# A change to a kernel

A Trainium2 kernel in Tile. Each change is traced through the code before it is run; then its result is given, and at the end why.

## The inputs

From the reference program:

~~~python
D_MODEL = 1024
BATCH = 1
SEQ = 256
DEPTH = 2
N_MEM = 256
N_MIXERS = 2
D_MIX = D_MODEL
ML_HEADS = 4
ML_HEAD_DIM = 192
ML_WIDTH = ML_HEADS * ML_HEAD_DIM
ML_CHUNK = 64
RG_WIDTH = 768
RG_BLOCKS = 8
RG_BLOCK_DIM = RG_WIDTH // RG_BLOCKS
RG_CONV = 4
RG_C = 8.0
XA_HEADS = 4
XA_HEAD_DIM = 64
XA_WIDTH = XA_HEADS * XA_HEAD_DIM
PEER_HEADS = 8
PEER_KEYS = 128
PEER_EXPERTS = PEER_KEYS * PEER_KEYS
PEER_HALF = 128
PEER_QDIM = 2 * PEER_HALF
PEER_TOPK = 16
PEER_TOK_BLOCK = 128
DN_ALPHA = (2 * DEPTH) ** 0.25
DN_BETA = (8 * DEPTH) ** -0.25
LN_EPS = 1e-5
N_A = (DEPTH + 1) // 2
N_B = DEPTH // 2
ML_IN = 4 * ML_WIDTH + 2 * ML_HEADS + XA_WIDTH
RG_IN = 2 * RG_WIDTH + XA_WIDTH
kernel_name = "hybrid_mlstm_rglru_peer_deepnorm"
~~~

The reference program's inputs, by name, type and shape:

~~~text
x: float32 [1, 256, 1024]
mem: float32 [1, 256, 1024]
mlstm_w_in: float32 [1, 1024, 3336]
mlstm_b_gates: float32 [1, 8]
mlstm_norm_g: float32 [1, 768]
rglru_w_in: float32 [1, 1024, 1792]
rglru_conv_w: float32 [1, 4, 768]
rglru_conv_b: float32 [1, 768]
rglru_w_a: float32 [1, 8, 96, 96]
rglru_b_a: float32 [1, 768]
rglru_w_x: float32 [1, 8, 96, 96]
rglru_b_x: float32 [1, 768]
rglru_lam: float32 [1, 768]
xattn_w_kv: float32 [2, 1024, 512]
w_out: float32 [2, 1024, 1024]
ln1_g: float32 [2, 1024]
ln1_b: float32 [2, 1024]
peer_w_q: float32 [2, 1024, 2048]
peer_subkeys: float32 [2, 2, 128, 128]
peer_u: float32 [2, 16384, 1024]
peer_v: float32 [2, 16384, 1024]
ln2_g: float32 [2, 1024]
ln2_b: float32 [2, 1024]
~~~

## The kernel

This version passes the check below. Parts that the changes do not touch are left out, as marked.

~~~python
import math
from contextlib import ExitStack
import concourse.bass as bass
import concourse.tile as tile
from concourse import mybir
F32 = mybir.dt.float32
F32R = mybir.dt.float32r
F16 = mybir.dt.float16
I32 = mybir.dt.int32
U32 = mybir.dt.uint32
AF = mybir.ActivationFunctionType
ALU = mybir.AluOpType
AX = mybir.AxisListType
PSUM = bass.MemoryType.PSUM
DRAM = bass.MemoryType.DRAM
P = 128
D = 1024
T = 256
DT = 8
ALPHA = 4.0 ** 0.25
EPS = 1e-5
GSCALE = 32768.0
N0 = 48
NS = T // 4
NH = P - N0
NEG = -1.0e30
SENT = -3.0e38
# ... lines 28 to 42 stand in the diff
EXTRA = 3
MIX_COLS = 0
GAP = 64
CAND = [(0, 1, 16, 0), (1, 1, 8, 16), (2, 1, 5, 24), (3, 1, 4, 29), (4, 1, 3, 33), (5, 3, 2, 36), (8, 8, 1, 42)]
NCAND = 50
ROWS = [(16, 16), (24, 8), (29, 5), (33, 4), (36, 3), (38, 2), (40, 2), (42, 2)]
TAIL0 = 42
LO, HI, ALL = slice(0, 64), slice(64, 128), slice(0, 128)
def value_order(kept):
    short = list(range(B_BEG)) + list(range(A_END, COLS))
    both = list(range(B_BEG, A_END))
    cols, n, ns = [], COLS, len(short)
    for k in range(n):
        more = (k + 1) * ns // n > k * ns // n
        cols.append((short if more else both).pop(0))
    dense = list(range(NJ, P))
    head, mid, tail = dense[:LEAD], dense[LEAD:-kept], dense[-kept:]
    out = [(c, None) for c in head]
    n, nd = len(mid) + COLS, len(mid)
    for k in range(n):
        if (k + 1) * nd // n > k * nd // n:
            out.append((mid.pop(0), None))
        else:
            out.append((None, cols.pop(0)))
    return out + [(c, None) for c in tail]
def blocks(col):
    return (0, 1) if col is None or B_BEG <= col < A_END else (0,) if col < B_BEG else (1,)
KMAP = [[(0, 0, ALL)], [(0, 1, LO), (1, 1, HI)], [(1, 0, ALL)], [(2, 0, ALL)], [(2, 1, LO), (3, 1, HI)], [(3, 0, ALL)]]
class Trunk:
    def __init__(self, ctx, tc, A, out):
        self.ctx, self.tc, self.nc, self.A, self.out = ctx, tc, tc.nc, A, out
        pool = lambda name, bufs=1, **k: ctx.enter_context(tc.tile_pool(name=name, bufs=bufs, **k))
        self.xp = pool("xp")
        self.const = pool("const")
        self.raw = pool("raw", RAW_BUFS)
        self.hl = pool("hl", HL_BUFS)
        self.small = pool("small", 2)
        self.ps = pool("ps", 8, space=PSUM)
        self.rows = pool("rows", 1, space=DRAM).tile([1 + NJ * P, T], F32, name="rows")
# ... lines 82 to 88 stand in the diff
        self.kept = {}
        self.loaded, self.split = {}, {}
    def bank(self):
        return self.ps.tile([P, 512], F32, name="bank")
    def copy(self, dst, src, scale=1.0):
        self.flip = not self.flip
        if self.flip:
            self.nc.scalar.activation(dst, src, AF.Copy, scale=scale)
        elif scale == 1.0:
            self.nc.vector.tensor_copy(dst, src)
        else:
            self.nc.vector.tensor_scalar(dst, src, scale, None, op0=ALU.mult)
    def add(self, ap, n, dest=None, keep=None, cuts=1):
        self.items.append((ap, n, dest, keep, [slice(i * n // cuts, (i + 1) * n // cuts) for i in range(cuts)]))
    def pump(self, upto):
        nc = self.nc
        upto = min(upto, len(self.items))
        while self.n_split < upto:
            i = self.n_split
            self.load(i + 1)
            ap, n, dest, keep, cuts = self.items[i]
            r, home = self.loaded.pop(i)
            self.n_split += 1
            if keep is not None:
                self.kept[keep] = r
                continue
            if type(dest) is int:
                h, l = self.extra[dest]
            elif dest is None:
                h = self.hl.tile([P, D], F32R, name="wH")[:, :n]
                l = self.hl.tile([P, D], F32R, name="wL")[:, :n]
            else:
                h, l = dest()
            for c in cuts:
                (nc.vector.tensor_copy if self.cast_dve else nc.scalar.copy)(h[:, c], r[:, c])
            k = n if getattr(dest, "pool", False) else min(n, self.pool_cols)
            if len(cuts) > 1:
                for c in cuts:
                    e = (nc.vector, nc.gpsimd)[c.start > 0]
                    e.tensor_sub(l[:, c], r[:, c], h[:, c].bitcast(F32))
                k = n
            elif k and self.chained:
                nc.vector.tensor_sub(l[:, k:], r[:, k:], h[:, k:].bitcast(F32))
                k += 2
                nc.gpsimd.tensor_sub(l[:, :k], r[:, :k], h[:, :k].bitcast(F32))
                k = n
            elif k:
                nc.gpsimd.tensor_sub(l[:, :k], r[:, :k], h[:, :k].bitcast(F32))
            if k < n:
                nc.vector.tensor_sub(l[:, k:], r[:, k:], h[:, k:].bitcast(F32))
            self.split[i] = (h, l)
            if home is None:
                self.n_flight -= 1
            else:
                self.slots.append(home)
            self.load(len(self.items))
    def load(self, upto):
        while self.n_load < upto:
            ap, n, _, _, cuts = self.items[self.n_load]
# ... lines 148 to 161 stand in the diff
                    self.nc.sync.dma_start(r[:, c], ap[:, c])
            self.loaded[self.n_load] = r, home
            self.n_load += 1
# ... lines 165 to 170 stand in the diff
            self.n_flight -= 1
        self.load(len(self.items))
    def next(self, ahead=HL_BUFS):
        while callable(self.items[self.n_got][2]) or self.items[self.n_got][3] is not None:
            self.pump(self.n_got + 1)
            self.split.pop(self.n_got, None)
            self.n_got += 1
        i = self.n_got
        self.pump(i + ahead)
        self.n_got += 1
        self.tick()
        return self.split.pop(i)
    def beside(self, gen):
        self.sides.append(gen)
    def tick(self):
        for g in list(self.sides):
            if next(g, self) is self:
                self.sides.remove(g)
    def finish_sides(self):
        while self.sides:
            self.tick()
    pool_cols = MIX_COLS
    chained = False
    cast_dve = False
    def mm3(self, out, sH, sL, mH, mL, start, stop):
        mm = self.nc.tensor.matmul
        mm(out, sH, mH, start=start, stop=False, skip_group_check=True)
        mm(out, sH, mL, start=False, stop=False, skip_group_check=True)
        mm(out, sL, mH, start=False, stop=stop, skip_group_check=True)
    def proj_t(self, ntile, mov):
        mH, mL = mov
        banks = [self.bank() for _ in range((ntile + 1) // 2)]
        for dt in range(DT):
            h, l = self.next()
            for j in range(ntile):
                c = slice(j * P, (j + 1) * P)
                self.mm3(banks[j // 2][:, (j % 2) * T:(j % 2 + 1) * T], h[:, c], l[:, c],
                         mH[:, dt, :], mL[:, dt, :], dt == 0 and j % 2 == 0, dt == DT - 1)
        return banks
    def proj_n(self, splits, stat, order=range(DT), tail=0, hook=(-1, None)):
        sH, sL = stat
        parts = [splits, (512, 256, 256) if tail else splits]
        banks = [[self.bank() for _ in p] for p in parts]
        late = []
        def products(tt, k, late):
            t = slice(tt * P, (tt + 1) * P)
            w = parts[tt][k]
            c0 = sum(parts[tt][:k])
            for n_, dt_, (h, l) in late:
                self.mm3(banks[tt][k][:, :w], sH[:, dt_, t], sL[:, dt_, t], h[:, c0:c0 + w], l[:, c0:c0 + w],
                         n_ == 0, n_ == last[tt])
        last = (DT - 1, DT - 1 - HL_BUFS if tail else DT - 1)
        for n, dt in enumerate(order):
            if n == hook[0]:
# ... lines 225 to 228 left out
            if tail and n + 1 == DT:
                break
# ... lines 231 to 251 left out
    def idle(self, n):
        b = self.bank()
        for _ in range(n):
# ... lines 255 to 258 left out
    def constants(self):
        nc, A, c = self.nc, self.A, self.const
# ... lines 261 to 280 left out
    def norm(self, y, last, early, fill=False):
        nc, x = self.nc, self.x
        fine = early or last
        while "b" not in self.kept:
# ... lines 285 to 291 left out
        def add(tt, k):
            if fine and tt and k:
                q0, n = 1 + k, 1
            else:
                q0, n = 2 * k, 2
            xs = x[:, tt, q0 * Q:(q0 + n) * Q]
            nc.vector.scalar_tensor_tensor(xs, xs, ALPHA, y[tt][k][:, :n * Q], op0=ALU.mult, op1=ALU.add)
            return tt, q0, n
# ... lines 300 to 341 left out
        if last:
# ... lines 343 to 359 left out
        if early:
# ... lines 361 to 367 left out
        scale_beside(0, 1 if early else 2)
        if early:
# ... lines 370 to 372 left out
        self.pool_cols = D
        self.pump(self.n_got + 2 + (2 if early else 1))
        self.pool_cols = MIX_COLS
        if early:
# ... lines 377 to 380 left out
        if early:
# ... lines 382 to 402 left out
        def rest():
# ... lines 404 to 409 left out
        self.beside(rest())
# ... lines 411 to 436 left out
    def xattn_scores(self, w, xqT):
# ... lines 438 to 448 left out
        def softmax():
            for i, s in enumerate(banks):
# ... lines 451 to 494 left out
    def mlstm_layer(self):
        nc, tc, A = self.nc, self.tc, self.A
        with ExitStack() as ctx:
# ... lines 498 to 508 left out
            nc.sync.dma_start(bg, A["b_gates"])
# ... lines 510 to 531 left out
            nc.sync.dma_start(self.cp, A["rg_par"])
# ... lines 533 to 580 left out
            def keys(t0, t1):
                for tl in range(t0, t1):
                    src = kg[tl // 2][:, (tl % 2) * T:(tl % 2 + 1) * T]
                    for h, part, rows in KMAP[tl]:
                        nc.scalar.activation(kT[rows, h, part, :], src[rows], AF.Copy, scale=192.0 ** -0.5)
# ... lines 586 to 588 left out
            ap = A["norm_g"]
            nc.sync.dma_start(ng, bass.AP(tensor=ap.tensor, offset=ap.offset, ap=[[0, P], [1, 768]]))
            nc.sync.dma_start(self.x, A["x"])
# ... lines 592 to 607 left out
            for h in range(4):
                parts = [(part, tl) for tl in range(6) for hh, part, _ in KMAP[tl] if hh == h]
                S = self.bank()
                for n, (part, tl) in enumerate(parts):
                    self.fp32(S[:, 0:T], kT[:, h, part, 0:P], qT[:, tl, :], n == 0, n == 1)
                for n, (part, tl) in enumerate(parts):
# ... lines 614 to 633 left out
            def head_norm():
# ... lines 635 to 637 left out
                sc = w.tile([P, 2, 4], F32, name="sc")
# ... lines 639 to 653 left out
                nc.vector.tensor_mul(sc, r2, dn)
                yield
                for h in range(4):
                    for tt in range(2):
                        nc.vector.tensor_scalar(hn[:, tt, h * 192:(h + 1) * 192], nb[h][:, tt, :192],
                                                mv[:, tt, h, 0:1], sc[:, tt, h:h + 1],
# ... lines 660 to 662 left out
                nc.scalar.activation(sc[:, 0, 0:1], sc[:, 0, 0:1], AF.Sigmoid)
# ... lines 664 to 684 left out
    def rglru_layer(self):
        nc, tc, A = self.nc, self.tc, self.A
        with ExitStack() as ctx:
# ... lines 688 to 695 left out
            nc.scalar.dma_start(wb, A["rg_blk"])
# ... lines 697 to 735 left out
            self.tick()
            self.cast_dve = True
            self.pump(self.n_got + 2)
            self.pool_cols = D
            self.pump(self.n_got + 3 + EXTRA)
            self.pool_cols = MIX_COLS
# ... lines 742 to 763 left out
            for co in range(6):
# ... lines 765 to 770 left out
                for z in range(2):
                    for n, ci in enumerate(cis):
# ... lines 773 to 782 left out
            last = self.xattn_out(1)
            scan(0)
            self.split_to(*last, dve)
# ... lines 786 to 792 left out
            self.pool_cols = D
            self.proj_n((512, 512), (self.mixH, self.mixL), (6, 7, 0, 1, 2, 3, 4, 5), HL_BUFS + 1,
                        (3, lambda: (scan(2), mixed(2, dve))))
    def top16(self, *lanes):
        nc = self.nc
        for step in range(5):
            for src, val, idx, t in lanes:
                if step == 0:
                    nc.vector.max(val[:, 0:8], src)
                elif step == 1:
                    nc.vector.max_index(idx[:, 0:8], val[:, 0:8], src)
                elif step == 2:
                    nc.vector.match_replace(t, val[:, 0:8], src, SENT)
                elif step == 3:
# ... lines 807 to 824 left out
    def routing(self, w, tt):
        nc = self.nc
        sv, si, tmp = self.sv[tt], self.si[tt], self.tmp
        self.pool_cols = D
# ... lines 829 to 832 left out
        for n, (a0, na, nb, o) in enumerate(CAND):
# ... lines 834 to 843 left out
        self.pool_cols = 0
# ... lines 845 to 854 left out
        nc.vector.tensor_tensor(ge[:, 0], self.edge, ff.unsqueeze(1).to_broadcast([P, 8, P]), op=ALU.is_le)
        nc.vector.tensor_scalar(over, ff, -float(TAIL0), 0.0, op0=ALU.add, op1=ALU.max)
# ... lines 857 to 880 left out
        nc.vector.scalar_tensor_tensor(ei, ef[:, 0], float(SKEW), ef[:, 1], op0=ALU.mult, op1=ALU.add)
# ... lines 882 to 910 left out
        nc.vector.tensor_tensor(flat(oh[:, 0:2]), two.rearrange("p z (q e t) -> p z q e t", q=2, t=2), pairs(self.gT[:, j]), op=ALU.mult)
        return oh
    def u_step(self):
        g = self.bank()
        h, l = self.next()
        for dt in range(DT):
            c = slice(dt * P, (dt + 1) * P)
            self.mm3(g[:, :T], h[:, c], l[:, c], self.xH[:, dt, :], self.xL[:, dt, :], dt == 0, dt == DT - 1)
        return g[:, :T]
    def finish(self, lo, hi, j, g, wp):
        nc = self.nc
        t0 = 4 * j
        lead = g is None
        if not lead:
            self.gated(hi, j, t0, g)
        wv = wp.rearrange("p (t e) -> p e t", t=4)
        ts = slice(t0, t0 + 4)
        n = j if lead else j + 1
        if n < NH:
            nc.scalar.activation(hi[:, n:, ts], wv[:, N0 + n:, :], AF.Copy, scale=1.0 / GSCALE)
        nc.vector.scalar_tensor_tensor(lo[:, :, ts], wv[:, :N0, :], 1.0 / GSCALE, lo[:, :, ts],
                                       op0=ALU.mult, op1=ALU.mult)
        nc.vector.scalar_tensor_tensor(hi[:, :n, ts], wv[:, N0:N0 + n, :], 1.0 / GSCALE,
                                       hi[:, :n, ts], op0=ALU.mult, op1=ALU.mult)
    def gated(self, hi, j, t0, g):
        nc = self.nc
        gl = g
        nc.scalar.activation(hi[:, j, t0:], gl[:, t0:], AF.Gelu)
        if t0:
            nc.scalar.activation(gl[:, :t0], gl[:, :t0], AF.Gelu)
            nc.vector.tensor_mul(hi[:, j, :t0], hi[:, j, :t0], gl[:, :t0])
    def part_of(self, c, n, tt):
        src = self.lo[:, c:c + n] if c < N0 else self.hi[:, c - N0:c - N0 + n]
        return src[:, :, tt * P:(tt + 1) * P]
    def dump(self, c, n, tt):
        rows = self.rows
        o = rows.offset + (1 + c * P) * T + tt * P
        self.nc.scalar.dma_start(bass.AP(tensor=rows.tensor, offset=o, ap=[[T, P], [P * T, n], [1, P]]),
                                 self.part_of(c, n, tt))
    def used(self, c, tt):
        self.nc.scalar.activation(self.junk, self.part_of(c, 1, tt)[:, 0], AF.Abs,
                                  accum_out=self.marks[:, tt, c:c + 1])
    def lists(self, layer):
        nc = self.nc
        words = self.lo.rearrange("p a b -> p (a b)")
        at = [0]
        def take(*shape, dt=F32):
            n = math.prod(shape)
            w = n if dt is not F16 else (n + 1) // 2
            v = words[:, at[0]:at[0] + w]
            at[0] += w
            assert at[0] <= 16 * T
            v = v if dt is F32 else v.bitcast(dt)
            if len(shape) == 2:
# ... lines 965 to 974 stand in the diff
        ones = take(OVER)
        aj, kM = take(NJ), take(NJ)
        kA, kB = [take(NJ) for _ in range(2)], [take(NJ) for _ in range(2)]
        R = take(NR)
        ids, id2 = take(NR), take(NR)
        sc, pos, ok, w0 = take(OVER), take(OVER), take(2), take(2)
        slot, W = take(OVER, dt=F16), take(OVER, 2, dt=F16)
# ... lines 982 to 988 stand in the diff
                nc.gpsimd.iota(ji, pattern=[[1, P]], base=0, channel_multiplier=-1)
                nc.gpsimd.iota(pi, pattern=[[1, NJ]], base=1, channel_multiplier=0)
                nc.gpsimd.iota(qi, pattern=[[1, 1]], base=1, channel_multiplier=1)
                nc.gpsimd.memset(one, 1.0)
                nc.gpsimd.memset(ones, 1.0)
            yield 1.25
        ts(tri, ji, 0.0, None, op0=ALU.is_gt)
        nc.vector.tensor_copy(jv, pi)
        nc.vector.tensor_copy(one1, qi)
        ts(pc, one1, -float(P), None, op0=ALU.add)
        stt(aj, mA, 0.0, jv, op0=ALU.is_gt, op1=ALU.mult)
        yield 1.0
        while not self.marked:
            yield None
        stt(kM, mB, 0.0, aj, op0=ALU.is_gt, op1=ALU.mult)
        stt(kB[0], mB, 0.0, jv, op0=ALU.is_gt, op1=ALU.mult)
# ... lines 1005 to 1024 stand in the diff
        yield None
        b = self.bank()
        low, tot = b[:, :OVER + 1], b[:, 32:33 + OVER]
        for o, w in ((low, tri), (tot, one)):
            nc.tensor.matmul(o, w, pr[:, :OVER + 1], start=True, stop=True, skip_group_check=True)
        nc.vector.tensor_copy(W[:, :, 0], R[:, O0:rest])
        ts(W[:, :, 1], pr[:, :OVER], one1, None, op0=ALU.mult)
        ts(pos, pr[:, :OVER], -BIG, BIG, op0=ALU.mult, op1=ALU.add)
        ts(ids, R, float(P), pc, op0=ALU.mult, op1=ALU.add)
# ... lines 1034 to 1050 stand in the diff
        for h in range(2):
            r = slice(h * OVER // 2, (h + 1) * OVER // 2)
            full = [P, OVER // 2, P]
            tt_(Q[:, r], self.iota2[:, :, 0].unsqueeze(1).to_broadcast(full),
                slot[:, r].unsqueeze(2).to_broadcast(full), op=ALU.is_equal)
        yield 3.0
        yield None
        yield None
        p = self.bank()[:, :2]
        for r in range(OVER):
            nc.tensor.matmul(p, Q[:, r], W[:, r], start=r == 0, stop=r == OVER - 1, skip_group_check=True)
        yield None
        yield None
        ts(w0, p, float(P), -float(P), op0=ALU.mult, op1=ALU.add)
        nc.vector.tensor_add(w0[:, 0:1], w0[:, 0:1], p[:, 1:2])
        ts(w0[:, 0:1], w0[:, 0:1], 0.0, ok[:, 0:1], op0=ALU.max, op1=ALU.mult)
        c = A_END - 1
        nc.vector.tensor_copy(crow[:, c:c + 1], w0[:, 0:1])
        ts(vrow[:, c:c + 1], w0[:, 0:1], 1.0, off, op0=ALU.max, op1=ALU.add)
        yield 0.8
    def dense(self, layer, go, words, y):
        nc, tc, rows = self.nc, self.tc, self.rows
        PEng, SPng = mybir.EngineType.PE, mybir.EngineType.SP
        rv = nc.values_load(go[0:1, 0:1], engines=[PEng, SPng], min_val=0, max_val=1)
        with tc.If(rv < 1):
            v, c = words[:, :512], words[:, 512:512 + T]
            for j in range(NJ):
                nc.sync.dma_start(c, rows[1 + j * P:1 + (j + 1) * P, :])
                for k in range(2):
                    nc.sync.dma_start(v, self.A["v"][layer, j][:, 512 * k:512 * (k + 1)])
                    for tt in range(2):
                        self.fp32(y[tt][k], c[:, tt * P:(tt + 1) * P], v, False, False)
    def peer_layer(self, layer):
        nc, tc, A = self.nc, self.tc, self.A
        with ExitStack() as ctx:
            wg = ctx.enter_context(tc.tile_pool(name=f"wglo{layer}", bufs=1))
            self.i12T = wg.tile([P, T // 4, 2, 4], F16, name="i12T")
            self.gT = wg.tile([P, T // 4, 2, 4], F16, name="gT")
            self.marks = wg.tile([P, 2, NJ], F32, name="marks")
            self.junk = wg.tile([P, P], F16, name="junk")
# ... lines 1091 to 1097 stand in the diff
                nc.scalar.dma_start(self.rows[0:1, :], z[0:1, :])
            right = ctx.enter_context(ExitStack())
            lo = right.enter_context(tc.tile_pool(name=f"lo{layer}", bufs=1, side="right")).tile([P, N0, T], F32,
                                                                                               name="wglo")
            self.lo = lo
            self.pool_cols = POOL_COLS
            with ExitStack() as rctx:
                w = rctx.enter_context(tc.tile_pool(name=f"rt{layer}", bufs=1))
                sk = w.tile([P, 2, P], F32, name="sk")
                nc.scalar.dma_start(sk, A["skT"][layer])
                self.iotac = w.tile([P, 16, 16], F16, name="iotac")
                nc.vector.tensor_copy(self.iotac, self.iota2[:, :16, 0:1].to_broadcast([P, 16, 16]))
                self.edge = w.tile([P, 8, P], F16, name="edge")
                self.wide = w.tile([P, 8, P], F16, name="wide")
                for r, (t0, n) in enumerate(ROWS):
                    nc.gpsimd.memset(self.edge[:, r], float(t0))
                    nc.gpsimd.memset(self.wide[:, r], float(n))
                self.sv = [w.tile([P, 8, 2, 16], F32, name=f"sv{tt}") for tt in range(2)]
                self.si = [w.tile([P, 8, 2, 16], U32, name=f"sidx{tt}") for tt in range(2)]
                self.tmp = w.tile([P, 4, P], F32, name="tmp")
                qT = w.tile([P, 16, T], F32, name="qT")
                ss = [w.tile([P, 16, P], F32, name=f"s{tt}") for tt in range(2)]
                def route():
                    for tt in range(2):
                        for q in range(2):
                            self.score(qT, sk, ss[tt], tt, q)
                            yield STEP_US
                    self.pool_cols = D
                    for tt in range(2):
                        yield from self.keys16(w, tt, ss[tt], range(4))
                    while not self.asked:
                        yield STEP_US
                    for tt in range(2):
                        for q in range(2, 4):
                            self.score(qT, sk, ss[tt], tt, q)
                        yield STEP_US
                    for tt in range(2):
                        yield from self.keys16(w, tt, ss[tt], range(4, 8))
                    yield from self.routing(w, 0)
                    first = self.ready
                    for n, c in enumerate(self.routing(w, 1)):
                        yield c
                        if n == LATE:
                            first()
                            yield 1.0
                    self.pool_cols = POOL_COLS
                    for _ in range(LATE):
                        yield STEP_US
                    self.ready()
                def paced():
                    budget = 0.0
                    for c in route():
                        budget -= c
                        while budget <= 0:
                            yield
                            budget += STEP_US - (0.2 + (D - self.pool_cols) / 960 if self.pool_cols < D else 0)
# ... lines 1154 to 1163 left out
                        self.beside(wait())
                    else:
                        self.asked = True
                prev = None
                for i in range(N0 + 1):
                    g = self.u_step() if i < N0 else None
                    if prev is not None:
                        nc.scalar.activation(lo[:, i - 1, :], prev, AF.Gelu)
                    prev = g
                self.finish_sides()
            hi_p = ctx.enter_context(tc.tile_pool(name=f"wghi{layer}", bufs=1))
            hi = self.hi = hi_p.tile([P, NH, T], F32, name="wghi")
            ready = [(max(33, c - N0 + 2), c) for c in range(NJ)]
            dumps = [(max(33 + 5 * k // 2, 8 * k + 9 - N0), 8 * k) for k in range(NJ // 8)]
            self.pool_cols, self.chained = HALF_COLS, True
            with ExitStack() as octx:
                self.ohp = octx.enter_context(tc.tile_pool(name=f"oh{layer}", bufs=2))
                oh = self.onehots(0)
                prev = None
                for j in range(NS):
                    g = self.u_step()
                    wp = self.bank()
                    for q in range(4):
                        qs = slice(q * P, (q + 1) * P)
                        for z in (0, 1):
                            nc.tensor.matmul(wp[:, qs], oh[:, 2, q // 2, :, q % 2], oh[:, z, q // 2, :, q % 2],
                                             start=z == 0, stop=z == 1, skip_group_check=True)
                    if prev is not None:
                        self.finish(lo, hi, j - 1, *prev)
                    for _ in range(4):
                        if ready and ready[0][0] <= j:
                            self.used(ready.pop(0)[1], 0)
                    if dumps and dumps[0][0] <= j:
                        self.dump(dumps.pop(0)[1], 8, 0)
                    if j + 1 < NS:
                        oh = self.onehots(j + 1)
                    prev = (g, wp)
                self.finish(lo, hi, NS - 1, *prev)
            assert not dumps and not ready, (dumps, ready)
            def tail_lists():
                lists = self.lists(layer)
                marks = [c for g in (4, 5, 7, 9, 11) for c in range(8 * g, 8 * g + 8)]
                budget, n = 0.0, 0
                while True:
                    budget = min(budget + LIST_US, LIST_US)
                    while lists and budget > 0:
                        c = next(lists, -1.0)
                        if c is None:
                            break
                        if c < 0:
                            lists = None
                            break
                        budget -= c
                    for _ in range(4):
# ... lines 1218 to 1228 stand in the diff
            for h in range(NS, NH + 1):
                g = self.u_step() if h < NH else None
                if prev is not None:
                    nc.scalar.activation(prev, prev, AF.Gelu)
                    nc.vector.tensor_mul(hi[:, h - 1, :], hi[:, h - 1, :], prev)
                if h < NH:
                    next(side)
                prev = g
            cp = ctx.enter_context(tc.tile_pool(name=f"cp{layer}", bufs=HL_BUFS))
            cp.tile([P, GAP], F32, name="gap", bufs=1)
            w = self.xp.tile([P, DT * 2 * T], F32, name="slots", tag="x")
            self.slots = [w[:, k * D:(k + 1) * D] for k in range(SLOTS)]
            kept = HL_BUFS + (EXTRA if layer else 0)
            order = self.order[layer]
            cols = [col for _, col in order if col is not None]
            place = {col: k % (NJ - N0) for k, col in enumerate(cols)}
            def coef(i):
                c, col = order[i]
                src = hi[:, place[col] if c is None else c - N0, :]
                tts = blocks(col)
                pool, z = (ends, i - NC + kept) if layer and i >= NC - kept else (cp, "")
                cH = pool.tile([P, T], F32R, name=f"cH{z}")
                cL = pool.tile([P, T], F32R, name=f"cL{z}")
                ts = slice(tts[0] * P, (tts[-1] + 1) * P)
# ... lines 1253 to 1263 stand in the diff
            def products(tt, c0, n, part):
                t = slice(tt * P, (tt + 1) * P)
                k, o = divmod(c0, 512)
                for i_, (h, l), (cH, cL) in part:
                    self.mm3(y[tt][k][:, o:o + n], cH[:, t], cL[:, t], h[:, c0:c0 + n], l[:, c0:c0 + n],
                             i_ == 0, i_ == NC - 1)
            for i in range(NC):
                if i + 2 > NC - 1:
                    self.pool_cols = 512
# ... lines 1273 to 1285 stand in the diff
                    right.close()
                    if layer == 0:
                        kv = self.later.enter_context(tc.tile_pool(name="kv1", bufs=1, side="right"))
                        m = right.enter_context(tc.tile_pool(name="mem1", bufs=1, side="right"))
                        self.mem_dest(kv, m)
                        m.tile([P, 80], F32, name="gap")
                        self.kvw = [(m.tile([P, D], F32R, name=f"kH{c}"), m.tile([P, D], F32R, name=f"kL{c}"))
                                    for c in range(3)]
                    else:
                        ends = right.enter_context(tc.tile_pool(name="ends", bufs=1, side="right"))
                        self.extra = [(ends.tile([P, D], F32R, name=f"eH{e}"),
                                       ends.tile([P, D], F32R, name=f"eL{e}")) for e in range(EXTRA)]
                if i + 2 < NC:
                    cs.append(coef(i + 2))
                if i + 1 > NC - kept:
                    continue
                for tt in blocks(order[i][1]):
                    for k in range(2):
                        products(tt, 512 * k, 512, late)
                late = []
            assert closed and not cols
            self.pool_cols = MIX_COLS
            if layer:
                products(0, 0, 512, late), products(0, 512, 512, late)
                ln = self.norm([y[0], [y[1][0], y[1][1][:, :256], y[1][1][:, 256:]]], True, False)
                next(ln), products(1, 0, 512, late)
                next(ln), products(1, 512, 256, late)
                next(ln), products(1, 768, 256, late)
                next(ln, None)
                right.close()
                return
            self.new_x()
            products(0, 0, 512, late[:-1]), products(0, 512, 512, late[:-1])
            ln = self.norm(y, False, False, True)
            products(0, 0, 512, late[-1:]), products(0, 512, 512, late[-1:]), next(ln)
            products(1, 0, 512, late), next(ln)
            products(1, 512, 512, late), next(ln), next(ln)
            out = self.mem_kv(self.kvw, lambda: next(ln, None))
            right.close()
            out()
    def plan(self):
        A = self.A
        def w(name, n, dts=range(DT)):
            for dt in dts:
                self.add(A[name][dt], n)
        def part(name, dst, k, pool=True):
            fl = lambda t: t[:, 2 * k:2 * k + 2, :].rearrange("p a b -> p (a b)")
            to = lambda: (fl(dst()[0]), fl(dst()[1]))
            to.pool = pool
            self.add(A[name][k], 512, to)
        def first(name):
            w(name, 1024, range(3))
            for k in range(4):
                part("memT", lambda: self.mem, k)
                w(name, 1024, (3 + k,))
            w(name, 1024, (7,))
        def norm(n, layer):
            for k in "gb":
                ap = A[f"{n}_{k}"][layer]
                self.add(bass.AP(tensor=ap.tensor, offset=ap.offset, ap=[[0, P], [1, D]]), D, None, k)
        def tail(layer):
            for i, dt in enumerate((6, 7, 0, 1, 2, 3, 4, 5)):
                self.add(A["w_out"][layer, dt], D, i - 2 if 0 <= i - 2 < EXTRA else None)
            norm("ln1", layer)
            for g in range(2):
                for dt in range(DT):
                    self.add(A["w_q"][layer, g, dt], D)
            for i in range(P):
# ... lines 1354 to 1359 stand in the diff
                    if k < 4:
                        part("memT", lambda: self.mem, k, False)
                    else:
                        self.add(A["wkv"][1, k - 4], D, lambda c=k - 4: self.kvw[c])
            norm("ln2", layer)
            if layer == 0:
                self.add(A["wkv"][1, 3], D)
        for dt in range(DT):
            self.add(A["xT"][dt // 2][:, dt % 2 * T:(dt % 2 + 1) * T], T,
                     lambda dt=dt: (self.xH[:, dt, :], self.xL[:, dt, :]))
            self.add(A["w0kg"][dt], 896, cuts=2 if dt < 2 else 1)
        first("w0qx")
        for c in range(4):
            self.add(A["wkv"][0, c], D)
        w("w0v", 768)
        w("w0o", 768)
        tail(0)
        w("w1x", 1024)
        w("w1g", 768)
        tail(1)
    def build(self):
        nc = self.nc
        with self.tc.manual_schedule():
            self.constants()
            self.plan()
            self.mlstm_layer()
            with ExitStack() as self.later:
                self.peer_layer(0)
                self.rglru_layer()
            self.peer_layer(1)
def tile_trunk(tc, A, out):
    with ExitStack() as ctx:
        Trunk(ctx, tc, A, out).build()
def layout(inp):
    import numpy as np
    a = {k: np.asarray(v) for k, v in inp.items()}
    c = np.ascontiguousarray
    o = {}
    rows = lambda w: w.reshape(DT, P, w.shape[-1])
    o["x"] = c(a["x"][0].reshape(2, P, D).transpose(1, 0, 2))
    tr = lambda z: c(z.reshape(T, 4, 2, P).transpose(1, 3, 2, 0).reshape(4, P, 512))
    o["xT"] = tr(a["x"][0])
    o["memT"] = tr(a["mem"][0])
    w = a["mlstm_w_in"][0]
    W = 768
    q, k, v, og, g, xq = np.split(w, [W, 2 * W, 3 * W, 4 * W, 4 * W + 8], axis=1)
    z = np.zeros((D, 28), w.dtype)
    o["w0kg"] = c(rows(np.concatenate([k, g[:, :4], z, g[:, 4:], z, z, z, np.zeros((D, 8), w.dtype)], axis=1)))
    o["w0qx"] = c(rows(np.concatenate([q, xq], axis=1)))
    o["w0v"], o["w0o"] = c(rows(v)), c(rows(og))
    o["b_gates"] = c(a["mlstm_b_gates"][0].reshape(2, 4).T)
    o["norm_g"] = a["mlstm_norm_g"][0]
    w = a["rglru_w_in"][0]
    gate, xr, xq = np.split(w, [W, 2 * W], axis=1)
    o["w1x"], o["w1g"] = c(rows(np.concatenate([xr, xq], axis=1))), c(rows(gate))
    col = lambda t: t.reshape(6, P).T
    o["rg_par"] = c(np.stack([col(a["rglru_conv_w"][0, j]) for j in range(4)] +
                             [col(a[n][0]) for n in ("rglru_conv_b", "rglru_b_a", "rglru_b_x", "rglru_lam")], axis=2))
# ... lines 1418 to 1435 left out
    i2, slot = np.meshgrid(np.arange(P), np.arange(P), indexing="ij")
# ... lines 1437 to 1443 left out
def kernel(**inputs):
# ... lines 1445 to 1451 left out
    for name, a in layout(inputs).items():
# ... lines 1453 to 1460 left out
~~~

## The check

Each version is built for the chip and then run in the instruction-level simulator with its race detector on. The run must end, and the outputs must be finite and agree with the reference within bounds. A version can fail by a data race, a semaphore race, a deadlock, NaN or inf, wrong values, a read of memory that it has not written, or a refusal by the build. The simulator fills memory that was never written with NaN and refuses most reads of bytes that still belong to an earlier tile. Tile gives a tile its slot at its first write; tiles of one tag take their slots in the order in which the code first writes them, while other ready work may be reordered; a deadlock over slots is found when the kernel is built.

## Change 1, to the kernel above

~~~diff
--- before.py
+++ after.py
@@ -28,15 +28,15 @@
 RAW_BUFS, HL_BUFS = 5, 3
 POOL_COLS = 512
 HALF_COLS = 384
-NJ = 96
-SIDE, MID, OVER = 16, 20, 16
+NJ = 104
+SIDE, MID, OVER = 20, 16, 16
 B_BEG, A_END, COLS = SIDE, SIDE + MID + 1, 2 * SIDE + MID + 1
 NC = P - NJ + COLS
 LEAD = 9
 SLOTS = 4
 BIG = 4096.0
 SKEW = 3
-LIST_US, BURST = 1.5, 4
+LIST_US, LOOK = 1.8, 14
 MEM_STEP, MEM_AT = 9, 14
 STEP_US = 3.05
 LATE = 3
@@ -82,7 +82,7 @@
         self.slots = []
         self.items = []
         self.order = [value_order(HL_BUFS + (EXTRA if layer else 0)) for layer in range(2)]
-        self.vrow = None
+        self.vrow, self.early, self.begun, self.values = None, {}, set(), set()
         self.flip = False
         self.sides = []
         self.n_load = self.n_split = self.n_got = self.n_flight = 0
@@ -148,14 +148,20 @@
             home = None
             if type(ap) is int and self.vrow is None:
                 break
-            if type(ap) is int and self.slots:
+            if self.n_load in self.early:
+                r = home = self.early.pop(self.n_load)
+            elif type(ap) is int and self.slots:
                 r = home = self.slots.pop(0)
             elif self.n_flight < RAW_BUFS:
                 r = self.raw.tile([P, D], F32, name="raw")[:, :n]
                 self.n_flight += 1
+            elif self.slots and self.n_load in self.values:
+                r = home = self.slots.pop(0)
             else:
                 break
-            if type(ap) is int:
+            if home is not None and self.n_load in self.begun:
+                pass
+            elif type(ap) is int:
                 self.gather(r, self.A["v"].rearrange("l i p d -> (l i p) d"), self.vrow[:, ap:ap + 1])
             else:
                 for c in cuts:
@@ -165,6 +171,15 @@
     def gather(self, dst, table, rows):
         self.nc.gpsimd.indirect_dma_start(out=dst, out_offset=None, in_=table,
                                           in_offset=bass.IndirectOffsetOnAxis(ap=rows, axis=0))
+    def begin(self):
+        for k in range(self.n_load, len(self.items)):
+            if not self.slots:
+                break
+            ap = self.items[k][0]
+            if type(ap) is int:
+                r = self.early[k] = self.slots.pop(0)
+                self.begun.add(k)
+                self.gather(r, self.A["v"].rearrange("l i p d -> (l i p) d"), self.vrow[:, ap:ap + 1])
     def release(self, *names):
         for n in names:
             del self.kept[n]
@@ -965,10 +980,13 @@
                 v = v.rearrange("p (a b) -> p a b", a=shape[0])
             return v
         crow, vrow, go, mA, mB = self.crow, self.vids, self.go, self.marks[:, 0], self.marks[:, 1]
-        NR = 2 * SIDE + MID + OVER + 8
-        O0 = SIDE + MID
+        S8 = -(-SIDE // 8)
+        M0 = 8 * S8
+        O0 = M0 + MID
         rest = O0 + OVER
-        B0 = rest + 4
+        B0 = rest + 8
+        NR = B0 + 8 * S8
+        assert MID % 8 == OVER % 8 == 0
         ji, pi, qi = take(P, dt=I32), take(NJ, dt=I32), take(1, dt=I32)
         jv, pc, one1 = take(NJ), take(1), take(1)
         tri, one, pr = take(P, dt=F16), take(P, dt=F16), take(OVER + 2, dt=F16)
@@ -982,7 +1000,7 @@
         Q = take(OVER, P, dt=F16)
         self.spare = take(512 + T)
         stt, ts, tt_ = nc.vector.scalar_tensor_tensor, nc.vector.tensor_scalar, nc.vector.tensor_tensor
-        for tick, g in enumerate((0, 1, 2, 3, 6, 8, 10)):
+        for tick, g in enumerate((0, 1, 2, 3, 6, 8, 10, 12)):
             nc.vector.tensor_reduce(mB[:, 8 * g:8 * g + 8], self.part_of(8 * g, 8, 1), axis=AX.X, op=ALU.max,
                                     apply_absolute_value=True)
             if tick == 4:
@@ -1005,20 +1023,26 @@
         nc.vector.tensor_sub(kA[0], aj, kM)
         nc.vector.tensor_sub(kB[0], kB[0], kM)
         yield 0.9
-        def ranks(dst, k, n, last):
+        part8 = take(2, 8)
+        def ranks(dst, k, n, some=None):
             for r in range(n):
                 d = dst[:, 8 * r:8 * r + 8]
                 nc.vector.max(d, k[r % 2])
-                if r + 1 < n or last:
+                if r + 1 == n and some is not None:
+                    nc.vector.tensor_copy(some[:, :SIDE % 8], d[:, :SIDE % 8])
+                    d = some
+                if r + 1 < n or some is not None:
                     nc.vector.match_replace(k[(r + 1) % 2], d, k[r % 2], 0.0)
-        ranks(R, kA, SIDE // 8, True)
-        yield 1.0
-        ranks(R[:, B0:], kB, SIDE // 8, True)
-        yield 1.0
-        nc.vector.tensor_add(kA[0], kA[0], kM)
-        nc.vector.tensor_add(kA[0], kA[0], kB[0])
+            return k[n % 2]
+        nc.gpsimd.memset(part8, -1.0)
+        leftA = ranks(R, kA, S8, part8[:, 0])
+        yield 1.5
+        leftB = ranks(R[:, B0:], kB, S8, part8[:, 1])
+        yield 1.5
+        nc.vector.tensor_add(kM, leftA, kM)
+        nc.vector.tensor_add(kA[0], leftB, kM)
         yield 0.5
-        ranks(R[:, SIDE:], kA, (MID + OVER + 4) // 8, False)
+        ranks(R[:, M0:], kA, (MID + OVER) // 8 + 1)
         over = R[:, O0:O0 + OVER + 1]
         ts(pr[:, :OVER + 1], over, 0.0, None, op0=ALU.is_gt)
         yield 2.2
@@ -1034,17 +1058,17 @@
         yield 0.8
         yield None
         nc.vector.tensor_tensor_scan(sc, ones, tot[:, :OVER], 0.0, op0=ALU.mult, op1=ALU.add)
-        ts(ok[:, 0:1], sc[:, OVER - 1:OVER], float(P), None, op0=ALU.is_le)
+        ts(ok[:, 0:1], sc[:, OVER - 1:OVER], -1.0, None, op0=ALU.is_le)
         stt(ok[:, 0:1], tot[:, OVER:OVER + 1], 0.0, ok[:, 0:1], op0=ALU.is_equal, op1=ALU.mult)
         nc.vector.tensor_copy(go, ok[:, 0:1])
         ts(ids, ids, 0.0, ok[:, 0:1], op0=ALU.max, op1=ALU.mult)
         off = float(layer * P * P - 1)
-        spans = ((0, B_BEG, 0, 2.0, 0.0), (B_BEG, A_END, B_BEG, 1.0, 0.0), (A_END, COLS, B0, 2.0, 1.0))
+        spans = ((0, B_BEG, 0, 2.0, 0.0), (B_BEG, A_END, M0, 1.0, 0.0), (A_END, COLS, B0, 2.0, 1.0))
         for c0, c1, r0, k, a in spans:
             ts(crow[:, c0:c1], ids[:, r0:r0 + c1 - c0], k, a, op0=ALU.mult, op1=ALU.add)
             ts(vrow[:, c0:c1], ids[:, r0:r0 + c1 - c0], 1.0, off, op0=ALU.max, op1=ALU.add)
         yield 2.0
-        self.ranked = True
+        self.vrow = self.vids
         nc.vector.tensor_sub(sc, sc, tot[:, :OVER])
         nc.vector.tensor_add(sc, sc, low[:, :OVER])
         nc.vector.tensor_add(slot, sc, pos)
@@ -1091,7 +1115,7 @@
             self.crow = wg.tile([P, COLS], I32, name="crow")
             self.vids = wg.tile([P, COLS], I32, name="vids")
             self.go = wg.tile([P, 1], I32, name="go")
-            self.vrow, self.marked, self.ranked = None, False, False
+            self.vrow, self.marked = None, False
             if layer == 0:
                 z = self.gT.rearrange("p a b c -> p (a b c)").bitcast(F32)
                 nc.gpsimd.memset(z[0:1, :], 0.0)
@@ -1218,11 +1242,13 @@
                         if marks:
                             self.used(marks.pop(0), 1)
                     self.marked = not marks
-                    if 3 * n // 4 > 3 * (n - 1) // 4 and 3 * n // 4 < NJ // 8:
-                        self.dump(8 * (3 * n // 4), 8, 1)
-                    self.dumped = 3 * n // 4 >= NJ // 8 - 1
+                    if 4 * n // 5 > 4 * (n - 1) // 5 and 4 * n // 5 < NJ // 8:
+                        self.dump(8 * (4 * n // 5), 8, 1)
+                    self.dumped = 4 * n // 5 >= NJ // 8 - 1
                     self.listed = not lists
                     n += 1
+                    if n >= NH - NS - 2:
+                        self.pool_cols, self.chained = 0, False
                     yield
             side = tail_lists()
             prev = None
@@ -1253,11 +1279,17 @@
                 self.split_to(cH[:, ts], cL[:, ts], src[:, ts])
                 return cH, cL
             halves = self.rows.rearrange("r (h t) -> (r h) t", h=2)
-            def coef_rows():
-                c = cols.pop(0)
-                h = blocks(c)
-                self.gather(hi[:, place[c], h[0] * P:(h[-1] + 1) * P], self.rows if len(h) > 1 else halves,
-                            self.crow[:, c:c + 1])
+            sent = [i for i, (_, col) in enumerate(order) if col is not None]
+            def coef_rows(i):
+                n = 0
+                while cols and sent[COLS - len(cols)] <= i + LOOK and n < 4:
+                    c = cols.pop(0)
+                    h = blocks(c)
+                    self.gather(hi[:, place[c], h[0] * P:(h[-1] + 1) * P], self.rows if len(h) > 1 else halves,
+                                self.crow[:, c:c + 1])
+                    n += 1
+            if self.vrow is not None:
+                self.begin()
             cs = [coef(0), coef(1)]
             y = self.y = [[self.bank() for _ in range(2)] for _ in range(2)]
             late, closed = [], False
@@ -1273,13 +1305,8 @@
                 late.append((i, self.next(min(HL_BUFS, NC - i)), cs.pop(0)))
                 if not closed:
                     next(side)
-                if self.vrow is not None and cols:
-                    coef_rows()
-                if self.vrow is None and self.ranked and self.dumped:
-                    self.vrow = self.vids
-                    self.pool_cols, self.chained = 0, False
-                    for _ in range(BURST):
-                        coef_rows()
+                if self.vrow is not None and self.dumped:
+                    coef_rows(i)
                 if not closed and self.vrow is not None and self.listed and i > 0:
                     closed = True
                     self.dense(layer, self.go, self.spare, y)
@@ -1354,6 +1381,7 @@
                 self.add(A["u"][layer, i], D)
             for i, (c, col) in enumerate(self.order[layer]):
                 e = i - NC + HL_BUFS + EXTRA
+                self.values.add(len(self.items))
                 self.add(A["v"][layer, c] if col is None else col, D, e if layer and 0 <= e < EXTRA else None)
                 k, r = divmod(i - MEM_AT, MEM_STEP)
                 if layer == 0 and r == 0 and 0 <= k < 7:
~~~

### Trace

1. The diff, hunk by hunk.
 - Constants: NJ 104, SIDE 20, MID 16, so B_BEG=20, A_END=37, COLS=57, NC=81. LIST_US is 1.8 and LOOK 14 replaces BURST.
 - `__init__`, `load`, `begin`: dictionaries for early gathers. Dense value rows may now use `self.slots`.
 - `lists`: R layout with S8=3, M0=24, O0=40, rest=56, B0=64, NR=88. One more reduce group, a `part8` scratch, a new `ranks`, and `ok` compared with -1.0.
 - `vrow` is set inside `lists`. The `ranked` flag goes.
 - `tail_lists`: dump pace 4/5; `pool_cols` is set to 0 late.
 - Value loop: `coef_rows(i)` looks ahead. `plan` records value items.

2. Scratch in `lo`, in words.
 - ji, pi, qi 233; jv, pc, one1 106; tri, one, pr 137; ones 16; aj, kM 208; kA, kB 416.
 - R 88; ids, id2 176; sc, pos, ok, w0 36; slot and W 24; Q 1024; spare 768; part8 16.
 - The sum is 3248, under `assert at[0] <= 16 * T` = 4096.

3. Are `lo` columns overwritten before their second half is dumped?
 - `4 * n // 5` dumps groups 0, 1, 2, 3, 4 at n=0, 2, 3, 4, 5, and group 12 at n=15. That is all 13 groups, and `dumped` becomes true at n=15.
 - With 1.8 per call, tick 4 and its iota run at n=2, before that trip's dump. They write only words below 492, which are columns 0 and 1, dumped at n=0.
 - Q and part8 reach words past 2048 (columns 8 on), but they are written after `marked`, at n=10 or later. Columns 8 to 15 were dumped at n=2.

4. Are all marks written?
 - Vector takes groups 0, 1, 2, 3, 6, 8, 10, 12; ScalarE takes 4, 5, 7, 9, 11. That covers 0 to 12.
 - For half 0, `ready` pops four per trip from j=33: 104 columns end at j=58. The last needs j≥57, so it fits.
 - `dumps` for k=12 has max(63, 57)=63, the last trip. `assert not dumps and not ready` holds.

5. `ranks`, by hand.
 - For A, r=0, 1, 2 alternates kA[0], kA[1], kA[0]. On r=2 four values go to `some`, whose other four are -1.0 from the memset and match no key.
 - The final `match_replace` writes kA[1], and k[3%2] returns it.
 - kM = leftA + kM; kA[0] = leftB + kM. The middle call has 5 rounds and fills R[24:64].
 - With R[0:24] and R[64:88] all 88 words are written before `ids` reads R. The memset is GpSimd on SBUF, which is legal.

6. `ts(ok[:, 0:1], sc[:, OVER - 1:OVER], -1.0, None, op0=ALU.is_le)`.
 - sc is a running sum of counts, so it is never below 0 and ok is always 0. `go` becomes 0, and `tc.If(rv < 1)` takes the dense branch in both layers. Does that give wrong values?
 - ids become 0. crow becomes 0, or 1 in the last span, so each gather reads `rows` row 0 or one of its halves.
 - That row is zeroed by `nc.scalar.dma_start(self.rows[0:1, :], z[0:1, :])`.
 - vrow is max(0, 1) + layer·P·P − 1, a valid finite row. Sparse products are therefore zero.
 - `dense` then adds columns 0 to 103 from `rows`, and 104 to 127 stay dense in `order`. Each column counts once, so the fallback is mathematically complete.

7. Does `dense` accumulate on live bits?
 - It runs with start=False and needs i > 0. Item 0 has col None, so its products have covered both blocks and both banks of each with start true.
 - The Trainium skill's PSUM page says a matmul without `first_mm` adds where the bit is set. All columns of the four y banks are set by then.
 - Its buffers v and c use `spare`, 768 words; lists finish before `listed`.

8. When is vrow set?
 - Marks empty at n=9. Costs run 0.9 and 1.5 at n=10, 1.5 at n=11, 0.5 and 2.2 at n=12, None at n=13, 0.8 then None at n=14, 2.0 at n=15.
 - The assignment follows that yield, so it runs at n=16, inside i=0. `begin` is not called in this flow.
 - `listed` comes at n=21, i=5, before the mem items planned after value 14.

9. Are coefficient rows gathered before `coef(i + 2)`?
 - The first sparse order index is 9, needed at i=7. At i=0 the bound 14 and `n < 4` send four rows (9 to 12).
 - Later trips send what enters the window; sparse density is 57 in 69 for layer 0. All are sent before the end, so `not cols` holds.
 - `place` wraps at 56, so only the 57th column reuses place 0, long after its first read.
 - The gather overwrites hi columns 0 to 55, all dumped by n=15.

10. Can dense rows take stale slots?
 - Layer 0 returns its four slots by `self.slots.append(home)`. In the last layer 1 u steps `load` reaches values with raw full, and `elif self.slots and self.n_load in self.values` can fire before `self.slots` is renewed.
 - Those views would belong to layer 0's "slots" tile, whose tag "x" may have passed to a later tile. Such a write could become a slot deadlock.
 - The body of `new_x`, which retires that tile, is left out, so whether the list is emptied there cannot be read. In layer 0 the list starts as `[]`, so it is safe.

11. Space.
 - crow, vids and marks grow 96 bytes per partition together. The total cannot be formed.

12. Weighing.
 - No printed line gives a certain failure. The forced fallback is exact by step 6.
 - The riskiest new access is the dense load into `self.slots` in layer 1; its closing line, if any, is in left-out code, and the next suspicion would be a deadlock.
 - For the fallback, the zeroed row 0 and the complete dumps close the case. The forecast is a pass with limited confidence.

Verdict before the run: it passes the check (chance of passing: 57 in 100).

### Result

The version deadlocked.

~~~text
DeadlockException: Deadlock detected!
Tile xHL_10715 (needed by I-10883, InstTensorCopy from kernel.py::263) is waiting for a slot of tag 'x' of pool 'xp' (bufs=1); all of that tag's slots are held by slots_8151.
Tile raw_10970 (needed by I-10971, InstDMACopy from kernel.py::168) is waiting for a slot of tag 'raw' (without tag= or offset=, a tile's tag is its name) of pool 'raw' (bufs=5); all of that tag's slots are held by raw_10766, raw_10788, raw_10790, raw_10796, raw_10802.
If the tiles on a line above must be live at the same time, raise bufs= for their tag or give some of them another tag.
  line 1485, in kernel: with _tile.TileContext(nc) as tc:
~~~

## Trying a fix

Step 10 found it: the build names slots_8151, most likely layer 0's tile, as holder of the one 'x' slot (bufs=1) that xHL_10715 needs at I-10883. The waiting raw_10970 probably follows. The list must be emptied once a layer's values are split.

~~~diff
--- before.py
+++ after.py
@@ -1332,4 +1332,5 @@
                 late = []
             assert closed and not cols
+            self.slots = []
             self.pool_cols = MIX_COLS
             if layer:
~~~

After the value loop every home view has been split and returned, so emptying the list leaves no later access to layer 0's tile and xHL can take slot 'x'. Layer 1's early dense loads then stop at five raw tiles until its own views exist, as layer 0's do. The remaining risks are a fault hidden behind this deadlock: space for NJ = 104, or the first dense load into the new slots. The always-taken dense branch looks exact by hand, so a pass is more likely than not. Chance of passing: 80 in 100.

The patched version passed the check.

The run confirms that emptying the list closes the deadlock and that no second fault was hidden behind it; it tests no hunk alone, and the patched version was not run on a chip. It also bears out that `slots_8151` is layer 0's tile: after layer 1's value loop no value is left to load, so only the emptying after layer 0 can change anything. The line that asks for `xHL` is left out. Since `ok` is always 0, every gathered coefficient comes from the zeroed row, so the pass does not test the values of the sparse path. The patch cures the fault and gives up no valid load, only stores into an old tile's views. `peer_layer` could empty the list as well, beside `self.vrow, self.marked = None, False`.

## Why change 1 failed

Tile frees a slot only after the last accessor of its tile. The new branch `elif self.slots and self.n_load in self.values` lets layer 1's leading dense values load into layer 0's views, so layer 0's tile keeps accessors that the code writes after `xHL`, while `xHL` waits for that tile's slot. Before the change, only sparse values could take a view, by `type(ap) is int and self.slots`, and loading stopped at them while `self.vrow is None`. Since `peer_layer` resets `self.vrow`, layer 1 could not touch the stale views before its own replaced them.

On a chip. The build stops while the instructions are being ordered, so no program exists and nothing reaches a chip.

The trace in hindsight. Step 10 reached the fault and let it go: it said that whether `new_x` empties the list "cannot be read", and the weighing in step 12 still came down on a pass. The diff leaves `new_x` untouched, and the version before it needed no clearing line there. The only printed assignments to `self.slots` in the failing version are in `__init__` and after the u steps of each layer.

Step 10 also left the event as "can fire"; five raws, the greedy `self.load(len(self.items))` and nine leading dense values (`LEAD = 9`) make it certain. Step 12's "No printed line gives a certain failure" falls with it.

The recounts in steps 2, 3, 8 and 9 hold. The forced fallback of step 6 (`-1.0` with `is_le`) is in the patched version too, and it passed.

To carry over. When a change lets a new kind of item draw from a persistent list of tile views, check that no item can take a view of an old tile once the code has gone on to a tile that needs its slot, and which old condition had kept the stale views unused. Emptying the list after the last valid use is one way.
